# A change to a kernel

A Trainium2 kernel in raw Bass. Each change is traced through the code before it is run; then its result is given, and at the end why.

## The inputs

From the reference program:

~~~python
D_MODEL = 1024
BATCH = 1
SEQ = 256
DEPTH = 2
SB_HEAD_DIM = 64
SB_HEADS = D_MODEL // 128
SB_WIDTH = SB_HEADS * SB_HEAD_DIM
SB_BLOCK = 128
SSM_GROUP = 16
SSM_WIDTH = D_MODEL // 4
SSM_GROUPS = SSM_WIDTH // SSM_GROUP
SSM_STATE = 64
SSM_DT_MIN = 1e-3
SSM_DT_MAX = 1e-1
SSM_MAX_RE = -1e-4
CONV_WIDTH = D_MODEL // 4
CONV_K = 3
N_BRANCH = 3
IN_SIZES = (SB_WIDTH, SB_WIDTH, SB_WIDTH, SSM_WIDTH, CONV_WIDTH, CONV_WIDTH, CONV_WIDTH, N_BRANCH * D_MODEL)
IN_COLS = sum(IN_SIZES)
IN_SPLITS = [sum(IN_SIZES[:i + 1]) for i in range(len(IN_SIZES) - 1)]
FF_DIM = 7 * D_MODEL // 2
N_EXPERTS = 8
TOP_K = 2
N_DENSE = (DEPTH + 1) // 2
N_MOE = DEPTH // 2
EPS = 1e-6
kernel_name = 'hybrid_sb_s5_shortconv_moe_trunk'
~~~

The reference program's inputs, by name, type and shape:

~~~text
x: float32 [1, 256, 1024]
norm_mix: float32 [2, 1024]
w_in: float32 [2, 1024, 5632]
ssm_lambda_re: float32 [2, 16, 64]
ssm_lambda_im: float32 [2, 16, 64]
ssm_log_dt: float32 [2, 16]
ssm_b_re: float32 [2, 16, 64, 16]
ssm_b_im: float32 [2, 16, 64, 16]
ssm_c_re: float32 [2, 16, 16, 64]
ssm_c_im: float32 [2, 16, 16, 64]
ssm_d: float32 [2, 256]
ssm_w_glu: float32 [2, 256, 256]
conv_w: float32 [2, 3, 256]
w_br_a: float32 [2, 512, 1024]
w_br_b: float32 [2, 256, 1024]
w_br_c: float32 [2, 256, 1024]
w_out: float32 [2, 1024, 1024]
norm_ffn: float32 [2, 1024]
dense_w_gate: float32 [1, 1024, 3584]
dense_w_up: float32 [1, 1024, 3584]
dense_w_down: float32 [1, 3584, 1024]
moe_w_router: float32 [1, 1024, 8]
moe_w_gate: float32 [1, 8, 1024, 3584]
moe_w_up: float32 [1, 8, 1024, 3584]
moe_w_down: float32 [1, 8, 3584, 1024]
final_norm: float32 [1024]
~~~

## The kernel

This version passes the check below. Parts that the changes do not touch are left out, as marked.

~~~python
import math
import concourse.bass as bass
from concourse import mybir
from contextlib import ExitStack
def trunk_kernel(nc, x, gain_mix, w_in, lam_re, lam_im, log_dt, b_re, b_im, c_re, c_im, ssm_d, w_glu,
                 conv_w, w_br_a, w_br_b, w_br_c, w_out, gain_ffn, dense_gate, dense_up, dense_down,
                 w_router, moe_gate, moe_up, moe_down, gain_final, out):
    F32 = mybir.dt.float32
    F32R = mybir.dt.float32r
    I32 = mybir.dt.int32
    BF16 = mybir.dt.bfloat16
    ALU = mybir.AluOpType
    ACT = mybir.ActivationFunctionType
    AX = mybir.AxisListType
    P = 128
    L = x.shape[0]
    D = x.shape[1]
    DEPTH = w_in.shape[0]
    KT = D // P
    TT = L // P
# ... lines 21 to 34 left out
    NE = w_router.shape[2]
    SLOTS = 96
    ROUNDS = -(-L // SLOTS)
    CAND = ROUNDS * NE
# ... lines 39 to 45 left out
    GU = D // UC
# ... lines 47 to 50 left out
    for c in range(NHC):
        DENSE += [f"G{c}", f"U{c}"] + ([f"D{c - 1}"] if c else [])
    DENSE += [f"D{NHC - 1}"]
    GRP = 32
    NG = SLOTS // GRP
    NSET = 2
    HW = FF // NSET
    CHUNK = HW // 4
    FTILES = HW // P
    HALF_UNITS = 8
# ... lines 61 to 66 stand in the diff
    BLOCKS = item_blocks(0)[:-1]
    for i in range(1, UNROLLED):
        gu, d = item_blocks(i)[:4], item_blocks(i)[4:]
        BLOCKS += gu[:2] + [("d", 1, i - 1)] + gu[2:] + d[:1]
    BLOCKS += [("d", 1, UNROLLED - 1)] + item_blocks(UNROLLED)
    LOOP_AT = len(BLOCKS) - 6
    assert LOOP_AT % 2 == 0
    def units_in(kind):
        return HALF_UNITS if kind == "gu" else D_UNITS
    def uses_in(kind):
        return HALF_UNITS // 2 if kind == "gu" else D_UNITS
    def span_of(kind, u):
        size = HW if kind == "gu" else UW
        return u * size, u * size + size
    FULL_AT, USED_AT, full, used = [], [], [[0] * HALF_UNITS for h in range(2)], 0
    for n, b in enumerate(BLOCKS):
# ... lines 83 to 86 left out
        USED_AT.append(used)
        used += uses_in(b[0])
    BLOCK_AT = {b: n for n, b in enumerate(BLOCKS)}
    FULL_STEP = [FULL_AT[LOOP_AT + 4 + h][u] - FULL_AT[LOOP_AT - 2 + h][u] if u < D_UNITS else 2
                 for h in range(2) for u in range(HALF_UNITS)]
    assert USED_AT[LOOP_AT] == UNROLLED * USED
    def used_through(n, u):
        return USED_AT[n] + (u // 2 if BLOCKS[n][0] == "gu" else u) + 1
    def freed_at(n, u):
        lo, hi = span_of(BLOCKS[n][0], u)
        kind = BLOCKS[n - 2][0]
        return max(used_through(n - 2, v) for v in range(units_in(kind))
                   if span_of(kind, v)[0] < hi and lo < span_of(kind, v)[1])
    OUT_COLS = D // 2
# ... lines 101 to 106 stand in the diff
    SPLIT = [u for u in STREAM if not u[1].startswith("br")]
    assert STREAM[-RING:] == SPLIT[-RING:] and CW == UC
    S0 = len(SPLIT)
    AHEAD = 3
    GATE_OF = {"A": 0, "B": 1, "C": 2}
    def mixer_source(l, name):
        n = int(name[-1])
        if name[:-1] in ("q", "k", "v"):
            return cols(w_in[l], QW * "qkv".index(name[0]) + UC * n)
        if name[:-1] in ("u", "h", "b", "c"):
            return cols(w_in[l], 3 * QW + CW * "uhbc".index(name[0]))
        if name[0] == "g":
            return cols(w_in[l], GATE0 + GATE_OF[name[1]] * D + UC * n)
# ... lines 120 to 163 left out
    assert NE % 2 == 0
    INDEX = {g: n for n, g in enumerate(GROUPS)}
# ... lines 166 to 170 left out
    XQ = D // 4
# ... lines 172 to 174 left out
    with ctx:
        def sb(name, shape, dt=F32):
            return ctx.enter_context(nc.sbuf_tensor(name, shape, dt))
        def sem(name):
            return ctx.enter_context(nc.semaphore(name))
# ... lines 180 to 198 left out
        slot_no = sb("slot_no", [P, SLOTS])
# ... lines 200 to 213 left out
        def carve(n):
            at[0] += n
            assert at[0] <= ARENA, at[0]
            return arena[:, at[0] - n:at[0]]
# ... lines 218 to 234 left out
        MERGED_AT = at[0]
        merged = carve(KT * L).rearrange("p (t n) -> p t n", n=L)
        xnT = merged
        x_in = arena[:, 0:TT * D].rearrange("p (t n) -> p t n", n=D)
# ... lines 239 to 243 left out
        EW = NG * CHUNK
        esilu = carve(EW).rearrange("p (g n) -> p g n", g=NG)
        erow = carve(EW)
        xe = carve(KT * 2 * SLOTS).rearrange("p (k n) -> p k n", n=2 * SLOTS)
        eh = carve(NSET * EW).rearrange("p (b f n) -> p b f n", b=NSET, n=SLOTS)
        XC4 = D // 4
        x_rows = carve(NG * XC4)
        h_tok = carve(TT * D).rearrange("p (t n) -> p t n", n=D)
        xn_tok = carve(TT * D).rearrange("p (t n) -> p t n", n=D)
        y_out = arena[:, MERGED_AT:MERGED_AT + D]
        y_odd = arena[:, MERGED_AT + D:MERGED_AT + D + OUT_COLS]
        pick = carve(TT * SLOTS).rearrange("p (t n) -> p t n", n=SLOTS)
        g_row = carve(D)
        rank = carve(TT * NE).rearrange("p (t n) -> p t n", n=NE)
        later = carve(TT * NE).rearrange("p (t n) -> p t n", n=NE)
        block_no = carve(NE)
        dest = carve(2 * TT).rearrange("p (c t) -> p c t", t=TT)
        ends = carve(2 * TT).rearrange("p (c t) -> p c t", t=TT)
# ... lines 262 to 267 left out
        best = carve(2 * TT).rearrange("p (c t) -> p c t", t=TT)
        scores = carve(L)
        token_rstd = carve(TT)
        order = carve(TT * NE).rearrange("p (t n) -> p t n", n=NE)
        stat = carve(TT * 8).rearrange("p (t n) -> p t n", n=8)
        XC = CAND - NE
        active = carve(XC)
        place = carve(XC)
        value = carve(XC)
# ... lines 277 to 282 stand in the diff
        quarter_at = carve(2 * TT * 4).rearrange("p (c t q) -> p c t q", t=TT, q=4)
        sumsq = carve(2 * TT).rearrange("p (t c) -> p t c", c=2)
        first_half = carve(TT)
        from_last = carve(2 * TT).rearrange("p (c t) -> p c t", t=TT)
        in_last = carve(2 * TT).rearrange("p (c t) -> p c t", t=TT)
        last_share = carve(TT)
        last_base = carve(1)
        sel = carve(TT * P)
        assert at[0] <= MERGED_AT
# ... lines 292 to 302 left out
        items = sb("items", [P, CAND + 3], I32)
# ... lines 304 to 306 left out
        y_late = hT[:, :, :].rearrange("p k n -> p (k n)").rearrange("p (t n) -> p t n", n=D)
        acc = ctx.enter_context(nc.psum_tensor("acc", [P, 4, 512], F32))
        ssm_y = ctx.enter_context(nc.psum_tensor("ssm_y", [P, CT, L], F32))
        work = ctx.enter_context(nc.psum_tensor("work", [P, WB, 512], F32))
        attn_z = acc[:, :, 0:AW]
        gate_banks = [acc[:, 2, :], acc[:, 3, :], ssm_y[:, :, :].rearrange("p t n -> p (t n)")]
        up_banks = [work[:, g, :] for g in range(NG)]
        picked_banks = [acc[:, 2, :], acc[:, 3, :], work[:, 1, :], work[:, 2, :]]
# ... lines 315 to 378 left out
        unit_used = sem("unit_used")
        silu_set = sem("silu_set")
        erow_ready = sem("erow_ready")
        eh_ready = sem("eh_ready")
# ... lines 383 to 391 left out
        y_left = sem("y_left")
        y_moved = sem("y_moved")
# ... lines 394 to 399 left out
        y_high = sem("y_high")
        y_low = sem("y_low")
        y_stored = sem("y_stored")
# ... lines 403 to 411 left out
        items_ready = sem("items_ready")
# ... lines 413 to 494 left out
        def _(sp):
# ... lines 496 to 499 left out
            for n, (l, name) in enumerate(STREAM):
                if n == 1:
                    sp.wait_ge(params_loaded, 16 * PARAMS)
                if name in ("gC0", "gB0"):
                    if name == "gB0":
                        sp.wait_ge(work_done, Group((l, "gC", KT - 1)).done)
                    elif l:
                        sp.wait_ge(work_done, Group((l - 1, "gB", KT - 1)).done)
                    w = w_br_c[l] if name == "gC0" else w_br_b[l]
                    sp.dma_start(unit_view(br_slot[:, :], "br"), rows(w)).then_inc(br_full, 16)
                if n >= RING:
                    old_l, old = STREAM[n - RING]
                    if old[:2] == "br":
                        sp.wait_ge(work_done, Group((old_l, "g" + old[2], KT - 1)).done)
                    else:
                        sp.wait_ge(lo_ready, SPLIT.index((old_l, old)) + 1)
                if name[0] in "GUD":
                    c = int(name[1:])
                    src = {"G": dense_gate, "U": dense_up, "D": dense_down}[name[0]][0]
                    src = rows(src[UC * c:UC * c + UC, :]) if name[0] == "D" else cols(src, UC * c)
                else:
                    src = mixer_source(l, name)
                sp.dma_start(unit_view(ring[:, n % RING, :], name), src).then_inc(slot_full[n % RING], 16)
            def load_unit(n, u, e, first_item=False):
                kind, which = BLOCKS[n][:2]
                src = moe_down if kind == "d" else (moe_gate, moe_up)[u % 2]
                w = (src[0, e:e + 1, :, :] if isinstance(e, int) else src[0, bass.ds(e, 1), :, :])
                w = w.rearrange("a k n -> (a k) n")
                if kind == "d":
                    w = w[HW * which:HW * which + HW, :].rearrange("(p f) n -> p f n", f=FTILES)[:, 2 * u:2 * u + 2, :]
                else:
                    k = BLOCKS[n][3] * (KT // 2) + u // 2
                    cols_of = slice(HW * which, HW * which + HW)
# ... lines 533 to 536 left out
                sp.dma_start(moe_view(n, u), w).then_inc(moe_full[n % 2 * HALF_UNITS + u], 16)
            def load_rows(i, c):
                if not isinstance(i, int) or i > 1:
                    sp.wait_ge(xe_ready, i - 1)
                else:
                    sp.wait_ge(routed_stored, 16 * 2 * TT * 4)
                blocks = routed_quarters.rearrange("(c p g) n -> c p (g n)", p=P, g=NG)
                block = (blocks[c:c + 1, :, :] if isinstance(c, int) else blocks[bass.ds(c, 1), :, :])
                sp.dma_start(x_rows, block.rearrange("a p n -> (a p) n")).then_inc(x_rows_loaded, 16)
            def store_rows(i, c):
                sp.wait_ge(y_high, i + 1)
                sp.wait_ge(y_low, i + 1)
                block = (routed[c * SLOTS:c * SLOTS + SLOTS, :] if isinstance(c, int) else
                         routed.rearrange("(c s) d -> c s d", s=SLOTS)[bass.ds(c, 1), :, :]
                         .rearrange("a s d -> (a s) d"))
                sp.dma_start(block, y_out[0:SLOTS, :]).then_inc(y_stored, 16)
            def load_block(n, e, waited=0, shift=0):
                for u in range(units_in(BLOCKS[n][0])):
                    if freed_at(n, u) > waited:
                        waited = freed_at(n, u)
                        sp.wait_ge(unit_used, shift + waited)
                    load_unit(n, u, e, BLOCKS[n][2] == 0)
                return waited
            for u in range(HALF_UNITS):
                lo, hi = span_of("gu", u)
                behind = max(m for m in range(RING)
                             if (len(STREAM) + m) % RING in range(lo // UW, (hi - 1) // UW + 1))
                sp.wait_ge(lo_ready, S0 + behind - RING + 1)
                load_unit(0, u, 0, True)
            sp.wait_ge(work_done, Group((DEPTH - 1, "gB", KT - 1)).done)
            sp.wait_ge(work_done, Group((DEPTH - 1, "wo", KT - 1)).done)
# ... lines 568 to 589 stand in the diff
                    c = sp.value_load(items[0:1, bass.ds(i, 1)], min_val=0, max_val=CAND - 1)
                    new = sp.value_load(items[0:1, bass.ds(i + 1, 1)], min_val=0, max_val=CAND - 1)
                    for n in range(LOOP_AT, LOOP_AT + 6):
                        load_block(n, c % NE, 0, (i - UNROLLED) * USED)
                        if n == LOOP_AT + 2:
                            load_rows(i + 1, new)
                        if n == LOOP_AT + 3:
                            store_rows(i - 1, old)
            for n in range(2 * TT):
                t, lo = n // 2, n % 2 * OUT_COLS
                sp.wait_ge(rows_ready, n + 1)
                sp.dma_start(out[t * P:t * P + P, lo:lo + OUT_COLS], out_tile[:, t, lo:lo + OUT_COLS])\
                    .then_inc(out_stored, 16)
            sp.wait_ge(out_stored, 16 * 2 * TT)
        @block.tensor
        def _(pe):
# ... lines 606 to 623 left out
            def accumulate(out_ap, pairs, start=True, stop=True, shared=False):
                for n, (a, b) in enumerate(pairs):
                    last = nc.tensor.matmul(out_ap, a, b, start=start and n == 0,
                                            stop=stop and n == len(pairs) - 1, skip_group_check=shared)
                return last
            def idle_products(n):
                for i in range(n):
                    nc.tensor.matmul(ssm_y[:, 0, 0:P], neg_ones[:, :], ident[:, :], start=True, stop=True,
                                     skip_group_check=True)
# ... lines 633 to 882 left out
            def turn_residual(t):
                for q in range(4):
                    last = nc.tensor.transpose(acc[:, t, q * P:q * P + P],
# ... lines 886 to 911 left out
            def gather_half(half):
                bank = begin(Group(("gather0", half)))
                for q in range(HALF):
                    d = (half * HALF + q) * P
                    last = accumulate(bank[:, q * SLOTS:q * SLOTS + SLOTS],
                                      [(xn_tok[:, t, d:d + P], pick[:, t, 0:SLOTS]) for t in range(TT)])
# ... lines 918 to 922 left out
            def unit(n, u, i):
                sem_no = n % 2 * HALF_UNITS + u
                if isinstance(i, int):
                    pe.wait_ge(moe_full[sem_no], 16 * FULL_AT[n][u])
                else:
                    pe.wait_ge(moe_full[sem_no], i * (16 * FULL_STEP[sem_no])
                               + 16 * (FULL_AT[n][u] - UNROLLED * FULL_STEP[sem_no]))
                return moe_view(n, u)
            def block_of(kind, which, i, part):
                key = (kind, which, i if isinstance(i, int) else UNROLLED)
                return BLOCK_AT[key + (part,) if kind == "gu" else key]
            def gate_up(which, i, first_slot):
                for k in range(KT):
                    n = block_of("gu", which, i, k // (KT // 2))
                    u = k % (KT // 2) * 2
                    for kind, banks in enumerate((gate_banks, up_banks)):
# ... lines 939 to 949 stand in the diff
                                last = nc.tensor.matmul(banks[g][GRP * q:GRP * q + GRP, 0:CHUNK], x,
                                                        w[:, q * CHUNK:q * CHUNK + CHUNK],
                                                        start=k == 0, stop=k == KT - 1, skip_group_check=True)
                    last.then_inc(unit_used, 1)
            def down(which, i):
                pe.wait_ge(eh_ready, i * NSET + (which + 1))
# ... lines 956 to 973 stand in the diff
            gate_up(0, 0, 0)
            for t in (0, 1):
                turn_residual(t)
            gate_up(1, 0, 0)
            pe.wait_ge(h_tok_ready, 2 * TT)
            down(0, 0)
            for i in range(1, UNROLLED):
                pe.wait_ge(xe_ready, i)
                gate_up(0, i, i % 2 * SLOTS)
                down(1, i - 1)
                gate_up(1, i, i % 2 * SLOTS)
                down(0, i)
            down(1, UNROLLED - 1)
            pe.wait_ge(share_ready, 1)
            for t in range(TT):
                last = nc.tensor.transpose(work[0:SLOTS, 0, t * P:t * P + P], pick[:, t, :], ident[:, :])
            last.then_inc(sel_turned, 1)
            pe.wait_ge(items_ready, 1)
            n_items = pe.value_load(items[0:1, CAND + 1:CAND + 2], min_val=NE, max_val=CAND)
            with pe.Fori(UNROLLED, n_items) as i:
                pe.wait_ge(xe_ready, i)
                for which in range(NSET):
                    gate_up(which, i, UNROLLED % 2 * SLOTS)
                for which in range(NSET):
                    down(which, i)
            for half in range(2):
                if half == 0:
                    pe.wait_ge(y_left, n_items)
                else:
                    pe.wait_ge(y_high, n_items)
                    pe.wait_ge(y_low, n_items)
                for t in range(TT):
                    nc.tensor.matmul(picked_banks[half * TT + t], sel[0:SLOTS, t * P:t * P + P],
                                     y_out[0:SLOTS, half * OUT_COLS:half * OUT_COLS + OUT_COLS],
                                     start=True, stop=True).then_inc(picked, 1)
        @block.scalar
        def _(act):
            chain = [0]
            def link(ins):
                chain[0] += 1
                ins.then_inc(act_chain, 1)
                act.wait_ge(act_chain, chain[0])
# ... lines 1016 to 1020 left out
            for par in range(2):
                src = log_dt[par:par + 1].rearrange("q l j -> q (l j)").to_broadcast([P // 2, DEPTH * SJ])
# ... lines 1023 to 1029 left out
            def split(s):
# ... lines 1031 to 1034 left out
                nc.scalar.activation(parts[:, s % PARTS, 0, :], ring[:, n % RING, :], ACT.Copy)\
                    .then_inc(hi_ready, 1)
            splits = Splitter(split)
            def x_high(src, source, value):
                for k in range(KT):
                    act.wait_ge(source, value(k))
                    nc.scalar.activation(x_parts[0][:, k, :], src[:, k, :], ACT.Copy).then_inc(xs_hi_ready, 1)
            def square(l, part, k):
# ... lines 1043 to 1047 left out
            def dense_x_high(k):
# ... lines 1049 to 1053 left out
                nc.scalar.activation(x_parts[0][:, k, :], xnT[:, k, :], ACT.Copy).then_inc(xs_hi_ready, 1)
# ... lines 1055 to 1077 left out
            for l in range(DEPTH):
# ... lines 1079 to 1083 left out
                for kind, t in STEPS:
# ... lines 1085 to 1088 left out
                    if kind == "q":
                        bank = arrived(Group((l, kind, t)))
                        nc.scalar.activation(qT[:, 2 * t:2 * t + 2, :].rearrange("p t n -> p (t n)"), bank[:, :],
                                             ACT.Copy, scale=SCALE).then_inc(q_ready, 1)
# ... lines 1093 to 1130 left out
                    elif kind == "wo":
                        if t == 0:
                            act.preload_act_table_set("natural_log_exp_and_others")
                        elif l == 0 and t == KT - 1:
                            for k in range(KT):
                                dense_x_high(k)
                            square(l, 1, KT - 2)
                        else:
                            square(l, 1, t - 1)
                square(l, 1, KT - 1)
                if l:
                    root_mean_square(l, 1)
                else:
                    act.wait_ge(zeros_ready, 1)
                    act.dma_start(routed.rearrange("(n p) d -> p n d", p=P),
                                  zeros.unsqueeze(1).to_broadcast([P, CAND * SLOTS // P, D]))\
                        .then_inc(routed_cleared, 16)
                    def hidden_high(n):
# ... lines 1149 to 1152 left out
                        nc.scalar.activation(h_parts[:, c % 2, 0, f, :], hid[:, n % 2, :], ACT.Copy)\
                            .then_inc(hid_hi_ready, 1)
                    for c in range(NHC):
# ... lines 1156 to 1169 left out
                        if c:
                            splits.upto(0, f"D{c - 1}")
                    hidden_high(DENSE_TILES - 1)
                    act.preload_act_table_set("natural_log_exp_and_others")
                    splits.upto(0, f"D{NHC - 1}")
            act.dma_start(g_row, gain_final[0:1, :].to_broadcast([P, D])).then_inc(row_loaded, 16)
            act.wait_ge(rstd_ready, 2 * DEPTH)
            for t in range(2 * TT):
                bank = arrived(Group(("tok", t)))
                nc.scalar.activation(xn_tok[:, t // 2, (t % 2) * 512:(t % 2) * 512 + 512], bank[:, :], ACT.Copy,
# ... lines 1180 to 1184 left out
            def keep_residual(n, t):
                act.wait_ge(h_turned, n + 1)
                nc.scalar.activation(h_tok[:, t // 2, (t % 2) * 512:(t % 2) * 512 + 512], acc[:, t, :], ACT.Copy)\
# ... lines 1188 to 1190 left out
            def move_half(g):
                bank = arrived(g)
                nc.scalar.activation(xe[:, 0:HALF, 0:SLOTS],
                                     bank[:, 0:HALF * SLOTS].rearrange("p (t n) -> p t n", n=SLOTS),
                                     ACT.Copy).then_inc(xe_act, 1)
            move_half(Group(("gather0", 0)))
            def silu_gates(which, i):
                n = BLOCK_AT["gu", which, i if isinstance(i, int) else UNROLLED, 1]
                done = USED_AT[n] + uses_in("gu")
                if isinstance(i, int):
                    act.wait_ge(unit_used, done)
# ... lines 1202 to 1209 stand in the diff
                done = USED_AT[n] + uses_in("d")
                if isinstance(i, int):
                    act.wait_ge(unit_used, done)
                else:
                    act.wait_ge(unit_used, i * USED + (done - UNROLLED * USED))
# ... lines 1215 to 1220 stand in the diff
            act.preload_act_table(ACT.Silu)
            for i in range(UNROLLED):
                silu_gates(0, i)
                if i == 0:
                    for n, t in ((2, 0), (3, 1)):
                        keep_residual(n, t)
                else:
                    rows_high(i - 1)
                silu_gates(1, i)
            rows_high(UNROLLED - 1)
            act.wait_ge(items_ready, 1)
            n_items = act.value_load(items[0:1, CAND + 1:CAND + 2], min_val=NE, max_val=CAND)
            with act.Fori(UNROLLED, n_items) as i:
                for which in range(NSET):
                    silu_gates(which, i)
                rows_high(i)
            act.preload_act_table_set("natural_log_exp_and_others")
            for half in range(2):
                lo = half * OUT_COLS
                for t in range(TT):
                    act.wait_ge(h_summed, half * TT + t + 1)
                    nc.scalar.activation(xn_tok[:, t, lo:lo + OUT_COLS], h_tok[:, t, lo:lo + OUT_COLS], ACT.Square,
                                         accum_out=sumsq[:, t, half:half + 1]).then_inc(square_halves, 1)
                    act.wait_ge(square_halves, half * TT + t + 1)
                    if half == 0:
                        link(nc.scalar.activation(first_half[:, t:t + 1], sumsq[:, t, 0:1], ACT.Identity,
                                                  bias=bias[:, 0:1], scale=1.0 / D))
                    else:
                        link(nc.scalar.activation(sumsq[:, t, 1:2], sumsq[:, t, 1:2], ACT.Ln,
                                                  bias=first_half[:, t:t + 1], scale=1.0 / D))
# ... lines 1251 to 1253 left out
        def _(dve):
            chain = [0]
            def link(ins):
                chain[0] += 1
                ins.then_inc(dve_chain, 1)
                dve.wait_ge(dve_chain, chain[0])
# ... lines 1260 to 1262 left out
            tt, ts, stt = nc.vector.tensor_tensor, nc.vector.tensor_scalar, nc.vector.scalar_tensor_tensor
# ... lines 1264 to 1267 left out
            def split(s):
                n = STREAM.index(SPLIT[s])
                dve.wait_ge(hi_ready, s + 1)
                tt(parts[:, s % PARTS, 1, :], ring[:, n % RING, :], parts[:, s % PARTS, 0, :].bitcast(F32),
                   ALU.subtract).then_inc(lo_ready, 1)
            splits = Splitter(split)
            def x_rest(event, src, k):
                dve.wait_ge(xs_hi_ready, event * KT + k + 1)
                tt(x_parts[1][:, k, :], src[:, k, :], x_parts[0][:, k, :].bitcast(F32), ALU.subtract)\
# ... lines 1277 to 1305 left out
            ts(upright, upright, -1.0, math.pi / 2, ALU.mult, ALU.add).then_inc(angle_ready, 1)
# ... lines 1307 to 1368 left out
            for l in range(DEPTH):
                if l:
                    normalise(l, 0)
                for kind, t in STEPS:
# ... lines 1373 to 1396 left out
                    elif kind == "softplus":
                        dve.wait_ge(log_ready, 2 * l + t + 1)
                        stt(attn[:, :, :], attn_z, 0.0, attn[:, :, :], ALU.max, ALU.add).then_inc(stay_ready, 1)
                    elif kind == "attend":
                        dve.wait_ge(attn_done, 2 * l + t + 1)
                        nc.vector.tensor_copy(qT[:, 2 * t:2 * t + 2, :], acc[:, 0:2, 0:L]).then_inc(attn_read, 1)
# ... lines 1403 to 1486 left out
                if l == 0:
                    def hidden_rest(n):
                        c, f = n // FT, n % FT
                        dve.wait_ge(hid_hi_ready, n + 1)
                        tt(h_parts[:, c % 2, 1, f, :], hid[:, n % 2, :], h_parts[:, c % 2, 0, f, :].bitcast(F32),
                           ALU.subtract).then_inc(hid_split, 1)
                    for c in range(NHC):
# ... lines 1494 to 1497 left out
                        for n in range(c * FT, c * FT + FT):
# ... lines 1499 to 1503 left out
                            tt(scaled_pair[:, n % 2, :, :], bank[:, :].rearrange("p (q n) -> p q n", n=L),
                               rstd[:, :].unsqueeze(1).to_broadcast([P, 2, L]), ALU.mult).then_inc(pair_scaled, 1)
# ... lines 1506 to 1511 left out
                        if c:
                            splits.upto(0, f"D{c - 1}")
                    hidden_rest(DENSE_TILES - 1)
                    splits.upto(0, f"D{NHC - 1}")
                    for b in range(4):
                        dve.wait_ge(down_banks, b + 1)
                        tt(hT[:, 2 * b:2 * b + 2, :].rearrange("p t n -> p (t n)"),
                           hT[:, 2 * b:2 * b + 2, :].rearrange("p t n -> p (t n)"), acc[:, b, :], ALU.add)\
                            .then_inc(h_ready, 1)
            link(ts(low_first, slot_no[:, 0:NE], -1.0, float(NE), ALU.mult, ALU.add))
# ... lines 1522 to 1531 left out
            link(tt(hits[:, :, :, :], logits.unsqueeze(1).to_broadcast(both),
                    stat[:, :, 0:2].rearrange("p t c -> p c t").unsqueeze(3).to_broadcast(both), ALU.is_equal))
            link(tt(hits[:, :, :, :], hits[:, :, :, :], low_first.unsqueeze(1).unsqueeze(1).to_broadcast(both),
                    ALU.mult))
            link(nc.vector.reduce_max(best[:, 0, :], hits[:, 0, :, :], AX.X))
            link(tt(mask1[:, :, :], hits[:, 0, :, :], best[:, 0, :].unsqueeze(2).to_broadcast([P, TT, NE]),
                    ALU.is_equal))
            link(stt(hits[:, 1, :, :], mask1[:, :, :], 0.0, hits[:, 1, :, :], ALU.is_equal, ALU.mult))
            link(nc.vector.reduce_max(best[:, 1, :], hits[:, 1, :, :], AX.X))
            link(tt(mask2[:, :, :], hits[:, 1, :, :], best[:, 1, :].unsqueeze(2).to_broadcast([P, TT, NE]),
                    ALU.is_equal))
            tt(chosen[:, :, :], mask1[:, :, :], mask2[:, :, :], ALU.add).then_inc(chosen_ready, 1)
            tt(stat[:, :, 2:3], stat[:, :, 1:2], stat[:, :, 0:1], ALU.subtract).then_inc(diff_ready, 1)
            bank = arrived(Group(("rank", 0)))
            dve.wait_ge(chosen_ready, 1)
            stt(order[:, :, :], bank[:, 0:TT * NE].rearrange("p (t n) -> p t n", n=NE), 1.0, chosen[:, :, :],
                ALU.add, ALU.mult)
            nc.vector.tensor_copy(total, bank[:, TT * NE:TT * NE + NE]).then_inc(rank_read, 1)
            dve.wait_ge(rank_read, 1)
            for t in range(TT):
# ... lines 1552 to 1561 stand in the diff
                link(tt(later[:, :, :], rank[:, :, :], chosen_by[:, :, :], ALU.mult))
                link(nc.vector.reduce_sum(dest[:, n, :], later[:, :, :], AX.X))
# ... lines 1564 to 1578 stand in the diff
            nc.vector.tensor_copy(items[:, :], listf).then_inc(items_ready, 1)
            def move_half(g):
                bank = arrived(g)
                nc.vector.tensor_copy(xe[:, HALF:KT, 0:SLOTS],
                                      bank[:, 0:HALF * SLOTS].rearrange("p (t n) -> p t n", n=SLOTS))\
                    .then_inc(xe_dve, 1)
            move_half(Group(("gather0", 1)))
            for floors, size in ((block_of_place, SLOTS), (group_of_place, GRP)):
                link(ts(floors[:, :, :], ends[:, :, :], -(size - 1) / 2.0, 1.0 / size, ALU.add, ALU.mult))
                link(ts(floors[:, :, :], floors[:, :, :], magic, None, ALU.add))
                link(ts(floors[:, :, :], floors[:, :, :], -magic, None, ALU.add))
            link(ts(quarter_at[:, :, :, 0], ends[:, :, :], float(NG), None, ALU.mult))
            link(stt(quarter_at[:, :, :, 0], group_of_place[:, :, :], float(1 - NG * GRP), quarter_at[:, :, :, 0],
                     ALU.mult, ALU.add))
            link(stt(quarter_at[:, :, :, 0], block_of_place[:, :, :], float(4 * SLOTS - NG), quarter_at[:, :, :, 0],
                     ALU.mult, ALU.add))
            for q in range(1, 4):
                last = ts(quarter_at[:, :, :, q], quarter_at[:, :, :, 0], float(q * SLOTS), None, ALU.add)
# ... lines 1597 to 1599 left out
            link(ts(stat[:, :, 4:5], stat[:, :, 3:4], 1.0, None, ALU.add))
            link(nc.vector.reciprocal(stat[:, :, 5:6], stat[:, :, 4:5]))
            link(tt(stat[:, :, 6:7], stat[:, :, 3:4], stat[:, :, 5:6], ALU.mult))
            first, second = dest[:, 0, :], dest[:, 1, :]
            link(tt(share[:, 2, :], first, second, ALU.is_lt))
            link(ts(share[:, 3, :], share[:, 2, :], -1.0, 1.0, ALU.mult, ALU.add))
            top, other = stat[:, :, 5], stat[:, :, 6]
            link(tt(share[:, 0, :], top, share[:, 2, :], ALU.mult))
            link(tt(share[:, 1, :], top, share[:, 3, :], ALU.mult))
            link(tt(first, other, share[:, 3, :], ALU.mult))
# ... lines 1610 to 1618 stand in the diff
            for t in range(TT):
                link(ts(pick[:, t, :], slot_no[:, :], from_last[:, 0, t:t + 1], None, ALU.is_equal))
                last = stt(pick[:, t, :], slot_no[:, :], from_last[:, 1, t:t + 1], pick[:, t, :],
                           ALU.is_equal, ALU.add)
            last.then_inc(share_ready, 1)
# ... lines 1624 to 1642 stand in the diff
                    .then_inc(y_low, 1)
            for i in range(UNROLLED):
                hidden(0, i)
                if i:
                    rows_low(i - 1)
                turn_rows(i + 1, (i + 1) % 2 * SLOTS)
                hidden(1, i)
            dve.wait_ge(sel_turned, 1)
            nc.vector.tensor_copy(sel[0:SLOTS, :], work[0:SLOTS, 0, 0:TT * P]).then_inc(sel_ready, 1)
            rows_low(UNROLLED - 1)
            dve.wait_ge(items_ready, 1)
            n_items = dve.value_load(items[0:1, CAND + 1:CAND + 2], min_val=NE, max_val=CAND)
            with dve.Fori(UNROLLED, n_items) as i:
                for which in range(NSET):
                    hidden(which, i)
                turn_rows(i + 1, UNROLLED % 2 * SLOTS)
                rows_low(i)
            dve.wait_ge(rest_added, 2 * TT)
            for n in range(2 * TT):
                t, lo = n % TT, n // TT * OUT_COLS
                dve.wait_ge(picked, n + 1)
                stt(h_tok[:, t, lo:lo + OUT_COLS], picked_banks[n], last_share[:, t:t + 1],
                    h_tok[:, t, lo:lo + OUT_COLS], ALU.mult, ALU.add).then_inc(h_summed, 1)
            dve.wait_ge(row_loaded, 16)
            for n in range(2 * TT):
                t, lo = n // 2, n % 2 * OUT_COLS
                dve.wait_ge(final_rstd, t + 1)
                stt(out_tile[:, t, lo:lo + OUT_COLS], h_tok[:, t, lo:lo + OUT_COLS], sumsq[:, t, 1:2],
                    g_row[:, lo:lo + OUT_COLS], ALU.mult, ALU.mult).then_inc(rows_ready, 1)
        @block.gpsimd
        def _(pool):
            chain = [0]
            def link(ins):
                chain[0] += 1
                ins.then_inc(pool_chain, 1)
                pool.wait_ge(pool_chain, chain[0])
            tt, ts = nc.gpsimd.tensor_tensor, nc.gpsimd.tensor_scalar
# ... lines 1680 to 1683 left out
            nc.gpsimd.affine_select(out=neg_incl[:, :], in_=neg_incl[:, :], compare_op=ALU.is_ge, fill=0.0,
                                    base=0, pattern=[[-1, P]], channel_multiplier=1).then_inc(consts_made, 1)
            link(nc.gpsimd.memset(before_me[:, :], 1.0))
            link(nc.gpsimd.affine_select(out=before_me[:, :], in_=before_me[:, :], compare_op=ALU.is_gt, fill=0.0,
# ... lines 1688 to 1693 left out
            numbers = vtmp[:, 0, 0:SLOTS].bitcast(I32)
            link(nc.gpsimd.iota(numbers, pattern=[[1, SLOTS]], base=0, channel_multiplier=0))
            nc.gpsimd.tensor_copy(slot_no[:, :], numbers).then_inc(consts_made, 1)
            def mask(ready, number, masked):
                pool.wait_ge(ready, number)
                for lo in (0, L):
                    blk = attn[:, :, lo:lo + P]
                    last = nc.gpsimd.affine_select(out=blk, in_=blk, compare_op=ALU.is_gt, fill=0.0,
# ... lines 1702 to 1804 left out
            pool.wait_ge(items_ready, 1)
# ... lines 1806 to 1808 left out
            pool.wait_ge(y_stored, last_item * 16)
# ... lines 1810 to 1858 left out
~~~

## The check

Each version is built for the chip and then run in the instruction-level simulator with its race detector on. The run must end, and the outputs must be finite and agree with the reference within bounds. A version can fail by a data race, a semaphore race, a deadlock, NaN or inf, wrong values, a read of memory that it has not written, or a refusal by the build. The simulator fills memory that was never written with NaN and refuses most reads of bytes that still belong to an earlier tile. The race detector takes semaphore waits and drains, with what follows from them, as order. Queue order serves between TensorE's matmuls and transposes, except in the row-tile case below; on another engine it does not order a compute instruction's write after an earlier compute instruction's read, whatever the distance. It also counts as data races, when nothing orders them, two engines on one PSUM bank and 32-partition quadrant, reads included; two matmuls from different row tiles of one tiling mode into one bank and quadrant; and two Pool instructions in which different Q7 cores both read or both write the same 16 partitions, the cores being counted from each operand's start partition. A wait on an engine's compute instruction covers its earlier compute instructions. Most reads of SBUF or PSUM bytes last written under another tensor's name are refused, padding included.

## Change 1, to the kernel above

~~~diff
--- before.py
+++ after.py
@@ -61,6 +61,24 @@
     D_UNITS = FTILES // 2
     USED = NSET * (KT + D_UNITS)
     UNROLLED = NE - 1
+    FEW = SLOTS - GRP
+    FEW_AT = (1, 3, 6)
+    SORTED_AT = [0] * NE
+    for r, at_item in enumerate(FEW_AT):
+        SORTED_AT[at_item] = r + 1
+    for r, at_item in enumerate([i for i in range(1, NE) if i not in FEW_AT]):
+        SORTED_AT[at_item] = len(FEW_AT) + r + 1
+    assert max(FEW_AT) < UNROLLED
+    def groups_of(i):
+        return NG - 1 if isinstance(i, int) and i in FEW_AT else NG
+    def groups_before(i, which, g):
+        if isinstance(i, int):
+            return sum(NSET * groups_of(j) for j in range(i)) + which * groups_of(i) + g
+        return i * (NG * NSET) + (which * NG + g - NSET * len(FEW_AT))
+    def full_items(i):
+        if isinstance(i, int):
+            return sum(groups_of(j) == NG for j in range(i))
+        return i - len(FEW_AT)
     assert KT == HALF_UNITS and HALF_UNITS * HW == D_UNITS * UW and NG == 3
     def item_blocks(i):
         return [("gu", 0, i, 0), ("gu", 0, i, 1), ("gu", 1, i, 0), ("gu", 1, i, 1), ("d", 0, i), ("d", 1, i)]
@@ -101,6 +119,7 @@
     OUT_ROUNDS = [[(0, 0, 0, 0, 0), (0, 0, 1, 0, 1), (0, 0, 2, 0, 2), (0, 1, 2, 0, 3)],
                   [(0, 1, 0, 1, 0), (0, 1, 1, 1, 1), (1, 1, 0, 1, 2), (1, 1, 1, 1, 3)],
                   [(1, 0, 0, 0, 0), (1, 0, 1, 0, 1), (1, 0, 2, 0, 2), (1, 1, 2, 0, 3)]]
+    FEW_ROUNDS = [[(kk, 0, 0, 0, 0), (kk, 0, 1, 0, 1), (kk, 1, 0, 1, 2), (kk, 1, 1, 1, 3)] for kk in range(2)]
     RING = 7
     PARTS = 3
     STREAM = [(0, n) for n in MIXER + DENSE] + [(1, n) for n in MIXER]
@@ -277,6 +296,14 @@
         grid = carve(XC * XC).rearrange("p (i c) -> p i c", c=XC)
         counts = carve(NE)
         listf = carve(CAND + 3)
+        crowd = carve(NE)
+        beats = carve(NE * NE).rearrange("p (i c) -> p i c", c=NE)
+        nth = carve(NE)
+        few = carve(NE)
+        cap = carve(NE)
+        step_up = carve(NE)
+        in_order = carve(NE)
+        over = carve(TT * NE).rearrange("p (t n) -> p t n", n=NE)
         total = carve(NE)
         block_of_place = carve(2 * TT).rearrange("p (c t) -> p c t", t=TT)
         group_of_place = carve(2 * TT).rearrange("p (c t) -> p c t", t=TT)
@@ -568,22 +595,27 @@
             for u in range(HALF_UNITS):
                 load_unit(1, u, 0, True)
             waited = 0
+            expert = [0] * (NE + 1)
             for n in range(2, LOOP_AT):
                 kind, which, i = BLOCKS[n][:3]
-                waited = load_block(n, i, waited)
+                if BLOCKS[n] == ("d", 0, 0):
+                    sp.wait_ge(items_ready, 1)
+                    expert[1] = sp.value_load(items[0:1, 1:2], min_val=0, max_val=NE - 1)
+                if BLOCKS[n] == ("gu", 1, i, 0) and i:
+                    expert[i + 1] = sp.value_load(items[0:1, i + 1:i + 2], min_val=0, max_val=NE - 1)
+                waited = load_block(n, expert[i], waited)
                 if BLOCKS[n] == (("gu", 1, i, 0) if i else ("d", 0, i)):
-                    load_rows(i + 1, i + 1)
+                    load_rows(i + 1, expert[i + 1])
                 if BLOCKS[n] == ("d", 0, i) and i:
-                    store_rows(i - 1, i - 1)
-            sp.wait_ge(items_ready, 1)
+                    store_rows(i - 1, expert[i - 1])
             n_items = sp.value_load(items[0:1, CAND + 1:CAND + 2], min_val=NE, max_val=CAND)
             new = sp.value_load(items[0:1, NE:NE + 1], min_val=0, max_val=CAND - 1)
             for n in range(LOOP_AT, LOOP_AT + 6):
-                waited = load_block(n, UNROLLED, waited)
+                waited = load_block(n, expert[UNROLLED], waited)
                 if n == LOOP_AT + 2:
                     load_rows(NE, new)
                 if n == LOOP_AT + 3:
-                    store_rows(UNROLLED - 1, UNROLLED - 1)
+                    store_rows(UNROLLED - 1, expert[UNROLLED - 1])
             with sp.If(n_items > NE):
                 with sp.Fori(NE, n_items) as i:
                     old = sp.value_load(items[0:1, bass.ds(i - 1, 1)], min_val=0, max_val=CAND - 1)
@@ -939,11 +971,15 @@
                         w = unit(n, u + kind, i)
                         if k == 0 and kind == 1 and isinstance(i, int) and (i, which) == (0, 0):
                             pe.wait_ge(xe_dve, 1)
-                        for g in range(NG):
+                        for g in range(groups_of(i)):
                             if k == 0 and (not isinstance(i, int) or i or which):
                                 if not isinstance(i, int) and (which, kind, g) == (0, 1, 0):
                                     pe.wait_ge(sel_ready, 1)
-                                free = i * (NG * NSET) + (NG * (which - 1) + g + 1)
+                                if isinstance(i, int):
+                                    old_i, old_set = (i, which - 1) if which else (i - 1, NSET - 1)
+                                    free = groups_before(old_i, old_set, min(g, groups_of(old_i) - 1) + 1)
+                                else:
+                                    free = groups_before(i, which - 1, g + 1)
                                 pe.wait_ge((silu_set, erow_ready)[kind], free)
                             x = xe[:, k, first_slot + g * GRP:first_slot + g * GRP + GRP]
                             for q in range(4):
@@ -956,18 +992,19 @@
                 if which == 0 and (not isinstance(i, int) or i):
                     pe.wait_ge(y_high, i)
                     pe.wait_ge(y_low, i)
+                rounds = OUT_ROUNDS if groups_of(i) == NG else FEW_ROUNDS
                 n = block_of("d", which, i, 0)
                 for u in range(D_UNITS):
                     w = unit(n, u, i)
                     begins = which == 0 and u == 0
                     ends = which == NSET - 1 and u == D_UNITS - 1
-                    for r, quads in enumerate(OUT_ROUNDS):
+                    for r, quads in enumerate(rounds):
                         for kk, half, g, b, q in quads:
                             last = nc.tensor.matmul(
                                 acc[GRP * q:GRP * q + GRP, b, :],
                                 eh[:, which, 2 * u + kk, g * GRP:g * GRP + GRP],
                                 w[:, kk, half * OUT_COLS:half * OUT_COLS + OUT_COLS],
-                                start=begins and r < 2, stop=ends and r > 0, skip_group_check=True)
+                                start=begins and r < len(rounds) - 1, stop=ends and r > 0, skip_group_check=True)
                     last.then_inc(unit_used, 1)
             pe.wait_ge(h_tok_ready, 2)
             pe.wait_ge(xe_act, 1)
@@ -1202,8 +1239,8 @@
                 else:
                     act.wait_ge(unit_used, i * USED + (done - UNROLLED * USED))
                 if not isinstance(i, int) or i or which:
-                    act.wait_ge(erow_ready, i * (NG * NSET) + NG * which)
-                for g in range(NG):
+                    act.wait_ge(erow_ready, groups_before(i, which, 0))
+                for g in range(groups_of(i)):
                     nc.scalar.activation(esilu[:, g, :], gate_banks[g][:, 0:CHUNK], ACT.Silu).then_inc(silu_set, 1)
             def rows_high(i):
                 n = BLOCK_AT["d", 1, i if isinstance(i, int) else UNROLLED]
@@ -1215,6 +1252,12 @@
                 if not isinstance(i, int) or i:
                     act.wait_ge(y_stored, i * 16)
                     act.wait_ge(y_low, i)
+                if groups_of(i) < NG:
+                    mid = OUT_COLS // 2
+                    nc.scalar.activation(y_out[0:FEW, 0:mid], acc[0:FEW, 0, 0:mid], ACT.Copy).then_inc(y_left, 1)
+                    nc.scalar.activation(y_out[0:FEW, mid:OUT_COLS], acc[0:FEW, 0, mid:OUT_COLS], ACT.Copy)\
+                        .then_inc(y_high, 1)
+                    return
                 nc.scalar.activation(y_out[0:SLOTS, 0:OUT_COLS], acc[0:SLOTS, 0, :], ACT.Copy).then_inc(y_left, 1)
                 nc.scalar.activation(y_odd[0:2 * GRP, :], acc[2 * GRP:P, 1, :], ACT.Copy).then_inc(y_moved, 1)
                 nc.scalar.activation(y_out[2 * GRP:SLOTS, OUT_COLS:D], acc[SLOTS:P, 0, :], ACT.Copy).then_inc(y_high, 1)
@@ -1552,10 +1595,30 @@
                 last = ts(pick[:, t, :], slot_no[:, :], 1.0, order[:, t, 0:1], ALU.add, ALU.is_equal)
             last.then_inc(pick_ready, 1)
             link(ts(rank[:, :, :], order[:, :, :], -1.0, None, ALU.add))
+            link(stt(crowd[:, :], total, float(NE), slot_no[:, 0:NE], ALU.mult, ALU.add))
+            link(ts(crowd[:, 0:1], slot_no[:, 0:1], -1.0, None, ALU.add))
+            square = [P, NE, NE]
+            link(tt(beats[:, :, :], crowd.unsqueeze(1).to_broadcast(square), crowd.unsqueeze(2).to_broadcast(square),
+                    ALU.is_lt))
+            link(nc.vector.reduce_sum(nth, beats[:, :, :], AX.X))
+            link(tt(beats[:, :, :], nth.unsqueeze(1).to_broadcast(square),
+                    slot_no[:, 0:NE].unsqueeze(2).to_broadcast(square), ALU.is_equal))
+            link(tt(beats[:, :, :], beats[:, :, :], slot_no[:, 0:NE].unsqueeze(1).to_broadcast(square), ALU.mult))
+            link(nc.vector.reduce_sum(in_order, beats[:, :, :], AX.X))
+            link(ts(few[:, :], nth, float(len(FEW_AT)), None, ALU.is_le))
+            link(ts(cap[:, :], few, float(FEW - SLOTS), float(SLOTS), ALU.mult, ALU.add))
+            link(ts(cap[:, 0:1], slot_no[:, 0:1], float(SLOTS), None, ALU.add))
+            link(ts(step_up[:, :], cap, -1.0, float(NE * SLOTS), ALU.mult, ALU.add))
             link(ts(block_no[:, :], slot_no[:, 0:NE], float(SLOTS), None, ALU.mult))
+            each = [P, TT, NE]
+            link(tt(over[:, :, :], order[:, :, :], cap.unsqueeze(1).to_broadcast(each), ALU.subtract))
             for r in range(1, ROUNDS):
-                link(ts(later[:, :, :], order[:, :, :], float(SLOTS * r + 1), float(SLOTS * (NE - 1)),
-                        ALU.is_ge, ALU.mult))
+                if r == 1:
+                    link(ts(later[:, :, :], over[:, :, :], 1.0, None, ALU.is_ge))
+                    link(tt(later[:, :, :], later[:, :, :], step_up.unsqueeze(1).to_broadcast(each), ALU.mult))
+                else:
+                    link(ts(later[:, :, :], over[:, :, :], float(SLOTS * (r - 1) + 1), float(SLOTS * (NE - 1)),
+                            ALU.is_ge, ALU.mult))
                 link(tt(rank[:, :, :], rank[:, :, :], later[:, :, :], ALU.add))
             link(tt(rank[:, :, :], rank[:, :, :], block_no.unsqueeze(1).to_broadcast([P, TT, NE]), ALU.add))
             for n, chosen_by in enumerate((mask1, mask2)):
@@ -1564,15 +1627,18 @@
             link(tt(ends[:, 0, :], dest[:, 0, :], dest[:, 1, :], ALU.min))
             link(tt(ends[:, 1, :], dest[:, 0, :], dest[:, 1, :], ALU.max))
             nc.vector.tensor_copy(places[:, :, :], ends[:, :, :]).then_inc(places_ready, 1)
+            link(tt(crowd[:, :], total, cap, ALU.subtract))
             for r in range(1, ROUNDS):
-                link(ts(active[:, (r - 1) * NE:r * NE], total, float(SLOTS * r), None, ALU.is_gt))
+                link(ts(active[:, (r - 1) * NE:r * NE], crowd, float(SLOTS * (r - 1)), None, ALU.is_gt))
             link(nc.vector.tensor_tensor_scan(place, active, active, 0.0, ALU.add, ALU.max))
             link(tt(value, active, slot_no[:, NE:CAND], ALU.mult))
             link(tt(grid[:, :, :], place.unsqueeze(1).to_broadcast([P, XC, XC]),
                     slot_no[:, 1:XC + 1].unsqueeze(2).to_broadcast([P, XC, XC]), ALU.is_equal))
             link(tt(grid[:, :, :], grid[:, :, :], value.unsqueeze(1).to_broadcast([P, XC, XC]), ALU.mult))
             link(nc.vector.reduce_sum(listf[:, NE:CAND], grid[:, :, :], AX.X))
-            link(nc.vector.tensor_copy(listf[:, 0:NE], slot_no[:, 0:NE]))
+            for i in range(NE):
+                last = nc.vector.tensor_copy(listf[:, i:i + 1], in_order[:, SORTED_AT[i]:SORTED_AT[i] + 1])
+            link(last)
             link(ts(listf[:, CAND:CAND + 1], slot_no[:, 0:1], 0.0, None, ALU.mult))
             link(ts(listf[:, CAND + 1:CAND + 2], place[:, XC - 1:XC], float(NE), None, ALU.add))
             link(ts(listf[:, CAND + 2:CAND + 3], place[:, XC - 1:XC], float(NE - 1), None, ALU.add))
@@ -1610,9 +1676,11 @@
             link(tt(second, other, share[:, 2, :], ALU.mult))
             link(tt(share[:, 0:2, :], share[:, 0:2, :], dest[:, :, :], ALU.add))
             link(nc.vector.reduce_max(last_base, value, AX.X))
-            link(ts(last_base, last_base, float(NE - 1), float(-SLOTS), ALU.max, ALU.mult))
+            link(tt(last_base, last_base, listf[:, NE - 1:NE], ALU.max))
+            link(ts(last_base, last_base, float(-SLOTS), None, ALU.mult))
             link(ts(from_last[:, :, :], ends[:, :, :], last_base, None, ALU.add))
             link(ts(in_last[:, :, :], from_last[:, :, :], 0.0, None, ALU.is_ge))
+            link(stt(in_last[:, :, :], from_last[:, :, :], float(SLOTS), in_last[:, :, :], ALU.is_lt, ALU.mult))
             link(tt(in_last[:, :, :], in_last[:, :, :], share[:, 0:2, :], ALU.mult))
             link(tt(last_share, in_last[:, 0, :], in_last[:, 1, :], ALU.add))
             link(tt(share[:, 0:2, :], share[:, 0:2, :], in_last[:, :, :], ALU.subtract))
@@ -1624,19 +1692,26 @@
             def hidden(which, i):
                 if not isinstance(i, int) or i or which:
                     dve.wait_ge(eh_ready, i * NSET + which)
-                for g in range(NG):
-                    dve.wait_ge(silu_set, i * (NG * NSET) + (NG * which + g + 1))
+                ng = groups_of(i)
+                for g in range(ng):
+                    dve.wait_ge(silu_set, groups_before(i, which, g + 1))
                     tt(erow[:, g * CHUNK:(g + 1) * CHUNK], esilu[:, g, :], up_banks[g][:, 0:CHUNK], ALU.mult)\
                         .then_inc(erow_ready, 1)
-                dve.wait_ge(erow_ready, i * (NG * NSET) + NG * (which + 1))
-                nc.vector.transpose(eh[:, which, :, :].rearrange("p f (g n) -> p f g n", g=NG),
-                                    erow[:, :].rearrange("p (g i f) -> p f g i", g=NG, f=FTILES)).then_inc(eh_ready, 1)
+                dve.wait_ge(erow_ready, groups_before(i, which, ng))
+                nc.vector.transpose(eh[:, which, :, :].rearrange("p f (g n) -> p f g n", g=NG)[:, :, 0:ng, :],
+                                    erow[:, :].rearrange("p (g i f) -> p f g i", g=NG, f=FTILES)[:, :, 0:ng, :])\
+                    .then_inc(eh_ready, 1)
             def turn_rows(i, first_slot):
                 dve.wait_ge(x_rows_loaded, i * 16)
                 nc.vector.transpose(xe[:, :, first_slot:first_slot + SLOTS].rearrange("p f (g n) -> p f g n", g=NG),
                                     x_rows[:, :].rearrange("p (g i f) -> p f g i", g=NG, f=KT)).then_inc(xe_ready, 1)
             def rows_low(i):
-                dve.wait_ge(y_moved, i + 1)
+                if groups_of(i) < NG:
+                    dve.wait_ge(unit_used, USED_AT[BLOCK_AT["d", 1, i]] + uses_in("d"))
+                    dve.wait_ge(y_stored, i * 16)
+                    nc.vector.tensor_copy(y_out[0:FEW, OUT_COLS:D], acc[FEW:P, 1, :]).then_inc(y_low, 1)
+                    return
+                dve.wait_ge(y_moved, full_items(i + 1))
                 if not isinstance(i, int) or i:
                     dve.wait_ge(y_stored, i * 16)
                 tt(y_out[0:2 * GRP, OUT_COLS:D], y_odd[0:2 * GRP, :], acc[0:2 * GRP, 1, :], ALU.add)\
~~~

### Trace

1. Hunks in order, with L=256, NE=8, SLOTS=96, ROUNDS=3, CAND=24, FEW=64, UNROLLED=7, USED=30.
- Helpers `groups_of`, `groups_before`, `full_items`; `SORTED_AT` = [0,1,4,2,5,6,3,7].
- `FEW_ROUNDS`: `acc` bank 0 quadrants 0-1, bank 1 quadrants 2-3.
- Eight carves, 128 words in all.
- SP: experts come from `items`; the `items_ready` wait moves up.
- `gate_up`: group count, `silu_set`/`erow_ready` waits.
- `down`: rounds and `start`.
- `silu_gates`: count and wait.
- `rows_high`: two-group branch, `y_left`, `y_high`.
- DVE: sort, `cap`, `rank`.
- `active`, `listf[0:8]`.
- `last_base`, `in_last`.
- `hidden`, `rows_low`: counts, partial transpose, `y_moved`.

2. Counts of `silu_set` and `erow_ready`. Groups per item are 3,2,3,2,3,3,2,3, so the totals before items 0..7 are 0,6,10,16,20,26,32,36. The dynamic form gives 7·6−6=36, which agrees. `silu_gates(1,1)` waits `erow_ready` 8 and `hidden(1,1)` waits `silu_set` 9, 10. `hidden(1,7)` waits 40, 41, 42. Each is the number that the matching instruction produces.

3. Bank release in unrolled `gate_up`. Item 1 set 0 waits 4, 5; set 1 waits 7, 8. Item 2 set 0 waits 9, 10, 10. Is the third bank free? It was last read in item 0 set 1, as increment 6, and 10 on the same engine covers it.

4. Bank release on the first loop trip. `groups_before(7, -1, g+1)` gives 34, 35, 36. Item 6 set 1 reads its two banks as increments 35 and 36. The wait for g=0 is therefore one short: can PE overwrite `gate_banks[0]` under ACT's read? Before the loop PE runs `down(1, 6)`, which begins `pe.wait_ge(eh_ready, i * NSET + (which + 1))`, value 14. That increment follows `dve.wait_ge(erow_ready, groups_before(i, which, ng))`, value 36, and that product followed `silu_set` 36. The chain orders both bank sets. Trip 8 waits 40, 41, 42, exactly item 7 set 1.

5. `down` with `FEW_ROUNDS`. Two rounds, so `start` holds for r=0 of the first unit: one start on each of four bank-quadrants, each used by a single group. `stop` falls on r=1 of the last unit. Only `eh` groups 0-1 are read, the ones the partial transpose writes. For full items `r < 2` is unchanged and restarts all eight bank-quadrants. The waits on `y_high` i and `y_low` i stay, and both branches increment each once per item.

6. Evacuation of a two-group item. ACT reads `acc[0:64, 0]` and DVE reads `acc[64:128, 1]`, different banks. Both wait `unit_used` for block ("d",1,i) and `y_stored` i·16 before writing disjoint columns of `y_out`. Does DVE's read meet ACT's read of `acc[2*GRP:P, 1]` from a neighbouring full item? The earlier one is covered by the `y_moved` wait in `rows_low(i-1)`, the later one by `act.wait_ge(y_low, i)`. The copy has one PSUM input and an SBUF output, each starting on a quadrant boundary (64 and 0). The Trainium skill, "VectorE: DVE Perf Modes", models input and output start quadrants separately, and its equal-start check concerns SBUF inputs of two-tensor instructions, which a copy is not.

7. `y_moved`. Full items are 0,2,4,5,7. `full_items(i+1)` gives 1,2,3,4 for i=0,2,4,5 and 8−3=5 for i=7. `y_left` still reaches `n_items`. `store_rows` reads `y_out[0:96]`; rows 64-95 keep finite data from the previous full item, and `cap` 64 places no token there.

8. Sort. `crowd` = total·8+e is distinct, and expert 0 gets −1. `beats[i,c]` = crowd[c] < crowd[i], so `nth` is the ascending rank with nth[0]=0. `in_order[r]` is the expert of rank r. `few` marks ranks ≤3, and `cap[0]` is reset to 96. Items 1, 3, 6 take ranks 1, 2, 3, exactly the experts with cap 64. `total` and `order` are covered by `dve.wait_ge(rank_read, 1)`. Every new instruction is linked. The eight `listf` copies write disjoint columns and `link(last)` covers them.

9. Placement. Take cap 64. Order 64 gives rank 63 in block e. Order 65 gives over=1 and rank 64+(768−64)=768, slot 0 of block 8+e. Order 161 gives over=97 and 160+704+672=1536, slot 0 of block 16+e. Order 256 gives 1631, slot 95. For cap 96 the step is 672, the old value. `active` tests total−cap > 0 and > 96, the same thresholds.

10. Last item. With extra items, max(`value`) ≥ 8 is the last listed block; without them `listf[:, 7]` wins. Blocks above the last one can now hold tokens, and the new `is_lt` SLOTS factor removes them from `in_last`. `pick` matches only slots 0-95. Both columns of `share` lose their `in_last` part. The Pool gather of the remaining rows is left out, apart from its `items_ready` and `y_stored` waits.

11. SP. `expert[1]` is loaded at ("d",0,0), before `load_rows(1, ...)` and block ("gu",0,1,0). `expert[2..7]` are loaded at ("gu",1,i,0) for i=1..6, each ahead of its first use. Can the earlier `items_ready` wait block? DVE increments it before `move_half`, and it needs no expert block. All loads follow the wait, and the values lie in 0..7.

12. DRAM order. Each block is stored after its own load, through the compute chain. The spare `load_rows(NE, new)` may read block 0. It waits `xe_ready` 7, from `turn_rows(7)`, which DVE issues after waiting `y_stored` 80, so the store of item 0 has landed.

13. Build. The carve in the arena grows by 512 bytes per partition; its start and the carves that set `MERGED_AT` are left out, so no total can be formed. SP now holds seven more loaded values and several hundred register-addressed DMAs; the Trainium skill does not say how many registers a sequencer offers. The partial transpose keeps 32-wide blocks, 14×2 of them per partition.

14. Weighing. No printed line yields a fault. The riskiest new access is the first loop trip's write to `gate_banks[0]` under a wait of 34 where 35 is needed, closed by the `eh_ready` 14 wait in `down(1, 6)`. The open risks are a build refusal over registers or the arena assert, then the unseen Pool gather. The version is expected to pass.

Verdict before the run: it passes the check (chance of passing: 70 in 100).

### Result

The version passed the check.

## Why change 1 passed

A near version failed with a data race:

~~~text
PsumBankConflict: PSUM bank conflict (core 0): Activation READ(acc) and the earlier DVE READ(acc) both use PSUM bank 0, partitions 64-95, and nothing orders them: the earlier instruction is DVE instruction #748 and engine Activation is only synchronized with DVE instructions through #743.
Prior Instruction I-14579 : DVE TensorCopy wait:S[y_stored]>=16 out=[dt.float32@arena_set+15108:[[16392, 64], [1, 256]]] in=[dt.float32@acc_set+131328:[[2048, 64], [1, 256]]]  update:S[y_low]++1
[cut]
~~~

From that version to this one:

~~~diff
--- before.py
+++ after.py
@@ -64,5 +64,4 @@
     FEW = SLOTS - GRP
     FEW_AT = (1, 3, 6)
-    FEW_COLS = 3 * D // 4
     SORTED_AT = [0] * NE
     for r, at_item in enumerate(FEW_AT):
@@ -121,5 +120,5 @@
                   [(0, 1, 0, 1, 0), (0, 1, 1, 1, 1), (1, 1, 0, 1, 2), (1, 1, 1, 1, 3)],
                   [(1, 0, 0, 0, 0), (1, 0, 1, 0, 1), (1, 0, 2, 0, 2), (1, 1, 2, 0, 3)]]
-    FEW_ROUNDS = [[(kk, 0, 0, 0, 0), (kk, 0, 1, 0, 1), (kk, 1, 0, 0, 2), (kk, 1, 1, 0, 3)] for kk in range(2)]
+    FEW_ROUNDS = [[(kk, 0, 0, 0, 0), (kk, 0, 1, 0, 1), (kk, 1, 0, 1, 2), (kk, 1, 1, 1, 3)] for kk in range(2)]
     RING = 7
     PARTS = 3
@@ -1255,6 +1254,7 @@
                     act.wait_ge(y_low, i)
                 if groups_of(i) < NG:
-                    nc.scalar.activation(y_out[0:FEW, 0:OUT_COLS], acc[0:FEW, 0, :], ACT.Copy).then_inc(y_left, 1)
-                    nc.scalar.activation(y_out[0:FEW, OUT_COLS:FEW_COLS], acc[FEW:P, 0, 0:FEW_COLS - OUT_COLS], ACT.Copy)\
+                    mid = OUT_COLS // 2
+                    nc.scalar.activation(y_out[0:FEW, 0:mid], acc[0:FEW, 0, 0:mid], ACT.Copy).then_inc(y_left, 1)
+                    nc.scalar.activation(y_out[0:FEW, mid:OUT_COLS], acc[0:FEW, 0, mid:OUT_COLS], ACT.Copy)\
                         .then_inc(y_high, 1)
                     return
@@ -1710,6 +1710,5 @@
                     dve.wait_ge(unit_used, USED_AT[BLOCK_AT["d", 1, i]] + uses_in("d"))
                     dve.wait_ge(y_stored, i * 16)
-                    nc.vector.tensor_copy(y_out[0:FEW, FEW_COLS:D], acc[FEW:P, 0, FEW_COLS - OUT_COLS:OUT_COLS])\
-                        .then_inc(y_low, 1)
+                    nc.vector.tensor_copy(y_out[0:FEW, OUT_COLS:D], acc[FEW:P, 1, :]).then_inc(y_low, 1)
                     return
                 dve.wait_ge(y_moved, full_items(i + 1))
~~~

The weakest place was the evacuation of a two-group item, where ACT and DVE read `acc` side by side. `rows_high` and `rows_low` both wait on `unit_used` and `y_stored`; neither waits on the other's read of the same item. The rule, from the check's statement and from the Trainium skill, "PSUM — Partial Sum Buffer": two engines on one bank and 32-partition quadrant collide, read against read, even on disjoint columns.

The near version had `(kk, 1, 0, 0, 2), (kk, 1, 1, 0, 3)`, placing the upper half in bank 0. ACT read `acc[FEW:P, 0, 0:FEW_COLS - OUT_COLS]`, columns 0-255, and DVE read columns 256-511 of the same partitions. The message matches: I-14579 reads at `acc_set+131328`, which is 64·2048+256 (partition 64, bank 0, column 256), under `y_stored>=16`, hence item 1. The ACT partner is cut from the message; it is likely that second Copy.

This version uses `(kk, 1, 0, 1, 2), (kk, 1, 1, 1, 3)`. ACT reads only `acc[0:FEW, 0, ...]` and DVE only `acc[FEW:P, 1, :]`. Full items do share bank 1, quadrants 2-3, with that copy through ACT's `acc[2 * GRP:P, 1, :]`; `y_moved` and `act.wait_ge(y_low, i)` order those. Chip behaviour: not run.

The trace in hindsight. Step 6 decided it, with step 5's bank map: ACT on bank 0, DVE on bank 1. Step 11's "it needs no expert block" agrees with the printed DVE lines before `items_ready`, which hold no expert wait; the rest of that path is left out. Recounted, totals 0,6,10,16,20,26,32,36, waits 34-36, `eh_ready` 14, ranks 768, 1536, 1631 and 128 words agree. The result settles step 13's doubts on registers and the arena assert, and the Pool gather for these inputs. Steps 10, 11 and 13 rested on left-out lines.

To carry over. When a change remaps matmul outputs in PSUM and splits their evacuation between ScalarE and VectorE, list bank and quadrant for each engine's read. Any shared pair needs a semaphore between the two reads, even where the columns are disjoint.
